# A change to a kernel

A Trainium2 kernel in Tile for eight cores. Each change is traced through the code before it is run; then its result is given, and at the end why.

## The inputs

From the reference program:

~~~python
D_MODEL = 1024
BATCH = 1
SEQ = 512
DEPTH = 2
EXPAND = 2
BRANCH = EXPAND * D_MODEL
N_HEADS = 16
QK_HALF = 64
V_DIM = 2 * QK_HALF
QK_WIDTH = N_HEADS * 2 * QK_HALF
N_MIXERS = 2
CHUNK = 128
SGU_GROUPS = 16
SGU_GROUP_DIM = BRANCH // SGU_GROUPS
N_BUCKETS = 32
MAX_DISTANCE = 128
Q_BLOCK = 128
EPS = 1e-6
N_ATTN = (DEPTH + 1) // 2
N_SGU = DEPTH // 2
kernel_name = "hybrid_diffattn_chunked_sgu"
_drawn_inputs = setup_float32
def setup_float32(seed: int = 0) -> dict:
    key = jax.random.key(0)
    ks = jax.random.split(key, 17)
    f32 = jnp.float32
    n = lambda k, shape, s: jax.random.normal(k, shape, f32) * s
    return {
        "x": n(ks[0], (BATCH, SEQ, D_MODEL), 1.0),
        "rel_bias": n(ks[1], (N_BUCKETS, N_HEADS), 0.5),
        "attn_norm": 1.0 + n(ks[2], (N_ATTN, D_MODEL), 0.02),
        "attn_w_in": n(ks[3], (N_ATTN, D_MODEL, 2 * QK_WIDTH + 2 * BRANCH), D_MODEL ** -0.5),
        "attn_lam_q1": n(ks[4], (N_ATTN, QK_HALF), 0.1),
        "attn_lam_k1": n(ks[5], (N_ATTN, QK_HALF), 0.1),
        "attn_lam_q2": n(ks[6], (N_ATTN, QK_HALF), 0.1),
        "attn_lam_k2": n(ks[7], (N_ATTN, QK_HALF), 0.1),
        "attn_subln": 1.0 + n(ks[8], (N_ATTN, V_DIM), 0.02),
        "attn_w_out": n(ks[9], (N_ATTN, BRANCH, D_MODEL), BRANCH ** -0.5),
        "sgu_norm": 1.0 + n(ks[10], (N_SGU, D_MODEL), 0.02),
        "sgu_w_in": n(ks[11], (N_SGU, D_MODEL, 3 * BRANCH), D_MODEL ** -0.5),
        "sgu_v_norm": 1.0 + n(ks[12], (N_SGU, BRANCH), 0.02),
        "sgu_w_s": n(ks[13], (N_SGU, SGU_GROUPS, CHUNK, CHUNK), CHUNK ** -0.5),
        "sgu_b_s": 1.0 + n(ks[14], (N_SGU, SGU_GROUPS, CHUNK), 0.02),
        "sgu_w_out": n(ks[15], (N_SGU, BRANCH, D_MODEL), BRANCH ** -0.5),
        "final_norm": 1.0 + n(ks[16], (D_MODEL,), 0.02),
    }
def setup_float32(seed=0):
    import zlib
    import numpy as np
    out = dict(_drawn_inputs(seed))
    spreads = {}
    factors = {'attn_lam_k1': 3.421,
     'attn_lam_q2': 3.625,
     'attn_subln': 5.257,
     'sgu_norm': 3.438,
     'sgu_v_norm': 8.0,
     'sgu_b_s': 6.214,
     'final_norm': 2.856}
    for name, (base, spread) in spreads.items():
        noise = np.random.default_rng([zlib.crc32(name.encode()), seed]).standard_normal(out[name].shape)
        drawn = base * np.exp(spread * noise) if base else spread * noise
        out[name] = __import__('jax').numpy.asarray(drawn.astype(out[name].dtype))
    for name, factor in factors.items():
        out[name] = (out[name] * factor).astype(out[name].dtype)
    return out
def setup_inputs():
    return {k: jnp.asarray(v).astype(jnp.bfloat16) for k, v in setup_float32(0).items()}
~~~

## The kernel

This version passes the check below.

~~~python
import math
import numpy as np
import concourse.bass as bass
from concourse import mybir
from concourse.libnrt import PhysicalAddress, get_dma_mask_from_physical, logical_to_physical_core_id
AF = mybir.ActivationFunctionType
OP = mybir.AluOpType
AX = mybir.AxisListType
BF = mybir.dt.bfloat16
F32 = mybir.dt.float32
CORE = ("core_a", "core_b", "hbm")
ALL = [list(range(8))]
EPS = 1e-6
def input_shard_spec():
    return {
        "rel_bias": (None, CORE),
        "sgu_v_norm": (None, CORE),
        "sgu_w_s": (None, CORE, None, None),
        "sgu_b_s": (None, CORE, None),
    }
def _bucket(n):
    if n < 16:
        return n
    big = 16 + int(np.float32(np.log(np.float32(n) / np.float32(16))) / np.float32(math.log(8.0)) * np.float32(16))
    return min(big, 31)
def kernel(tc, ins, outs):
    nc = tc.nc
    V, S, G, T, SP = nc.vector, nc.scalar, nc.gpsimd, nc.tensor, nc.sync
    import ml_dtypes
    cst = np.zeros((128, 384), np.float32)
    cst[:, 0:128] = np.eye(128)
    cst[:, 128:256] = np.eye(128)[::-1]
    cst[:, 256:384] = np.triu(np.ones((128, 128)))
    oh = np.zeros((33, 640), np.float32)
    for j in range(640):
        n = 511 - j
        if n >= 0:
            oh[_bucket(n), j] = 1.0
        else:
            oh[32, j] = 1.0
    cst_d = nc.inline_tensor(cst.astype(ml_dtypes.bfloat16), name="cst_tab")
    oh_d = nc.inline_tensor(oh.astype(ml_dtypes.bfloat16), name="oh_tab")
    rb_d = nc.dram_tensor("rb_scratch", [2, 640], BF)
    I32 = mybir.dt.int32
    lam_init = 0.8 - 0.6 * math.exp(0.0)
    with tc.sbuf_pool(name="sb", bufs=1) as sb, tc.sbuf_pool(name="wk", bufs=3) as wk, \
         tc.psum_pool(name="ps", bufs=8) as psp:
        def t(name, shape, dt=BF):
            return sb.tile(shape, dt, name=name)
        def ps(name, shape, dt=F32, tag="P"):
            return psp.tile(shape, dt, name=name, tag=tag, bufs={"P": 3, "S": 3, "O": 2}[tag])
        yA = [t(f"yA{h}", [128, 8, 64]) for h in range(2)]
        hA = [t(f"hA{i}", [128, 2, 8, 64]) for i in range(4)]
        vss = t("vss", [128, 8, 4], F32)
        R2 = t("R2", [128, 8, 64])
        zA = [t(f"zA{h}", [128, 8, 64]) for h in range(2)]
        fin_all = t("fin_all", [64, 8, 1024])
        shared = [*yA, *hA, R2, vss, *zA, fin_all]
        with tc.collective(replica_groups=ALL, shared_outs=[s[:] for s in shared], sems=14) as cc, \
                tc.manual_schedule():
            sem = iter(cc.sems)
            def a2a(dst, src):
                s = next(sem)
                inc = cc.remote_dma_broadcast_einops(dst[:], src, remote_sem=s, rearrange="R p (S f) -> S p R f")
                cc.wait_inc(s, inc, acquire=[dst[:]])
            def ag(dst, src, pat="R p f -> S p R f"):
                s = next(sem)
                inc = cc.remote_dma_broadcast_einops(dst[:], src, remote_sem=s, repeat=pat)
                cc.wait_inc(s, inc, acquire=[dst[:]])
            def after(d, other):
                tc.add_manual_dep(d.ins, other.ins.name, mybir.DependencyInfo(
                    mybir.DependencyClass.Sync, mybir.DependencyReason.DATA), reason="keep the link free")
            xs = sb.tile([128, 4, 1024], BF, name="xs", tag="xs")
            C = t("C", [128, 384])
            ident, Jm, triT = C[:, 0:128], C[:, 128:256], C[:, 256:384]
            ohs = t("ohs", [33, 640])
            tab = t("tab", [33, 2])
            grow = t("grow", [27, 128])
            lv = t("lv", [1, 4, 64])
            warmt = t("warmt", [128, 128])
            jkt = t("jkt", [128, 1024])
            dex = t("dex", [128, 1], F32)
            dsq = t("dsq", [128, 1], F32)
            V.memset(warmt[:], 0.0)
            V.memset(tab[32:33, :], -1e30)
            Gx = t("Gx", [128, 1024])
            gsrc = ins["attn_norm"][0:1, :]
            SP.dma_start(out=Gx[:], in_=bass.AP(gsrc.tensor, gsrc.offset, [[0, 128], [1, 1024]]))
            SP.dma_start(out=C[:], in_=cst_d[:])
            for i in range(3):
                (SP if i == 2 else S).dma_start(out=xs[:, i, :], in_=ins["x"][0, i * 128:(i + 1) * 128, :])
            S.activation(dex[:], warmt[:, 0:1], AF.Tanh)
            SP.dma_start(out=ohs[:], in_=oh_d[:])
            SP.dma_start(out=tab[0:32, :], in_=ins["rel_bias"][:, :])
            pid = SP.partition_id()
            for i, nm_ in enumerate(["attn_lam_q1", "attn_lam_q2", "attn_lam_k1", "attn_lam_k2"]):
                G.dma_start(out=lv[:, i, :], in_=ins[nm_][:, :])
            ones = t("ones", [128, 128])
            G.memset(ones[:], 1.0)
            onef = t("onef", [128, 128], F32)
            G.memset(onef[:], 1.0)
            epst = t("epst", [128, 1], F32)
            G.memset(epst[:], EPS)
            exps = t("exps", [128, 4, 4], F32)
            for i, e in enumerate((-0.5, 0.5, -1.0, -2.0)):
                G.memset(exps[:, i, :], e)
            ptmp = t("ptmp", [128, 4], F32)
            bsr = t("bsr", [128, 256])
            G.memset(bsr[:], 0.0)
            halfs = t("halfs", [128, 128])
            G.memset(halfs[:], 0.5)
            def gpow(out, in_, add, e):
                p, n = in_.shape[0], in_.shape[1]
                if add is not None:
                    G.tensor_scalar(ptmp[0:p, 0:n], in_, add, None, OP.add)
                    in_ = ptmp[0:p, 0:n]
                G.tensor_tensor(out, in_, exps[0:p, (-0.5, 0.5, -1.0, -2.0).index(e), 0:n], OP.pow)
            wi = ins["attn_w_in"][0].rearrange("(k p) (s c) -> p k s c", p=128, c=256)
            w = sb.tile([128, 4, 8, 256], BF, name="w", tag="w")
            def load_w(s, a, b):
                return SP.dma_start(out=w[:, s, a:b, :], in_=wi[:, a:b, bass.ds(pid + 8 * s, 1), :])
            wl = [load_w(0, 0, 4), load_w(0, 4, 8)]
            SP.dma_start(out=xs[:, 3, :], in_=ins["x"][0, 384:512, :])
            for s_ in range(1, 4):
                for a_ in (0, 4):
                    wl.append(load_w(s_, a_, a_ + 4))
                    if s_ > 1 or a_:
                        after(wl[-1], wl[-3])
            def warm(n):
                wt_ = ps("warm", [128, 128])
                for _ in range(n):
                    T.matmul(wt_[:], warmt[:], warmt[:], start=True, stop=True)
            warm(34)
            rsb = t("rsb", [2, 640])
            gc = t("gc", [128, 27], F32)
            Gb = t("Gb", [128, 2, 512])
            hT = t("hT", [128, 8, 512])
            hG = t("hG", [128, 8, 512])
            ss = t("ss", [128, 4], F32)
            jkv = t("jkv", [128, 1024])
            rs = t("rs", [128, 4], F32)
            dR = t("dR", [128, 4, 128], F32)
            tps = {}
            def xg_(i):
                return hT[:, 2 * i:2 * i + 2, :].rearrange("p k f -> p (k f)")
            def gmul(i):
                V.tensor_tensor(xg_(i), xs[:, i, :], Gx[:], OP.mult)
            def square(i):
                S.activation(jkt[:], xs[:, i, :], AF.Square, scale=1.0 / 32, accum_out=ss[:, i:i + 1])
            def turn(i):
                for hf in range(2):
                    tps[i, hf] = tp = ps("tp", [128, 4, 128], BF, tag="PS"[hf])
                    for k in range(4):
                        T.transpose(tp[:, k, :], xg_(i)[:, (hf * 4 + k) * 128:(hf * 4 + k + 1) * 128], ident)
            def turned(i, hf):
                dst = hG[:, hf * 4:hf * 4 + 4, i * 128:(i + 1) * 128]
                if hf == 0 or i == 3:
                    V.tensor_copy(dst, tps[i, hf][:])
                else:
                    S.activation(dst, tps[i, hf][:], AF.Copy)
            def rstd(a, b):
                gpow(rs[:, a:b], ss[:, a:b], EPS, -0.5)
                for i in range(a, b):
                    V.tensor_scalar(dR[:, i, :], ident, rs[:, i:i + 1], None, OP.mult)
            square(0)
            gmul(0)
            turn(0)
            gmul(1)
            turned(0, 0)
            turned(0, 1)
            turn(1)
            gmul(2)
            turned(1, 0)
            turned(1, 1)
            V.tensor_tensor_reduce(jkv[:], xs[:, 1, :], xs[:, 1, :], 1.0 / 1024, 0.0, OP.mult, OP.add, ss[:, 1:2])
            qT = [t(f"qT{h}", [128, 512]) for h in range(2)]
            kT = [t(f"kT{h}", [128, 512]) for h in range(2)]
            vs = t("vs", [128, 4, 256])
            sg = t("sg", [128, 4, 256])
            R = t("R", [128, 512], F32)
            pq = [ps("pj", [128, 512]) for h in range(2)]
            def qproj(r, kh):
                for h in range(2):
                    for k in range(kh * 4, kh * 4 + 4):
                        T.matmul(pq[h][:, r:r + 256], w[:, 0, k, h * 128:(h + 1) * 128], hG[:, k, r:r + 256],
                                 start=(k == 0), stop=(k == 7))
            def kproj(h):
                pj = ps("pj", [128, 512])
                for k in range(8):
                    T.matmul(pj[:], w[:, 1, k, h * 128:(h + 1) * 128], hG[:, k, :], start=(k == 0), stop=(k == 7))
                return pj
            def qe(h):
                V.scalar_tensor_tensor(qT[h][:], pq[h][:], 0.125, R[:], OP.mult, OP.mult)
            def ke(h, pj):
                V.tensor_tensor(kT[h][:], pj[:], R[:], OP.mult)
            pvs = {}
            def proj_n(s_, b):
                pvs[s_, b] = pj = ps("pjv", [128, 256])
                for k in range(8):
                    T.matmul(pj[:], hG[:, k, b * 128:(b + 1) * 128], w[:, s_, k, :], start=(k == 0), stop=(k == 7))
            def v_(b):
                S.activation(vs[:, b, :], pvs[2, b][:], AF.Copy, scale=rs[:, b:b + 1])
            def gate(b):
                th = wk.tile([128, 256], F32, name="th", bufs=2)
                S.activation(th[:], pvs[3, b][:], AF.Tanh, scale=hrs[:, b:b + 1])
                V.scalar_tensor_tensor(sg[:, b, :], th[:], 1.0, pvs[3, b][:], OP.add, OP.mult)
            nm = t("nm", [128, 2, 4, 2], F32)
            ll = t("ll", [128, 2, 4, 2], F32)
            rl = t("rl", [128, 2, 4], F32)
            sps_, Ps, sSs, dgs, pts, aTs, ops = {}, {}, {}, {}, {}, {}, {}
            def SC(h, i):
                n = (i + 1) * 128
                for f in range(2):
                    sps_[h, i, f] = sp = ps("sp", [128, 512], tag="S")
                    lo, hi = 64 * f, 64 * f + 64
                    T.matmul(sp[:, 0:n], qT[h][lo:hi, i * 128:(i + 1) * 128], kT[h][lo:hi, 0:n], start=True, stop=True)
            def MX(h, i):
                n = (i + 1) * 128
                for f in range(2):
                    sSs[h, i, f] = sS = wk.tile([128, 512], F32, name="sS", bufs=4)
                    V.tensor_tensor_reduce(sS[:, 0:n], sps_[h, i, f][:, 0:n], Gb[:, h, 512 - n:512], -1.0, 3e38,
                                           OP.add, OP.min, nm[:, h, i, f:f + 1])
            def EX(h, i):
                n = (i + 1) * 128
                Ps[h, i] = P = wk.tile([128, 2, n], BF, name=f"P{i}", bufs=2)
                for f in range(2):
                    S.activation(P[:, f, 0:n], sSs[h, i, f][:, 0:n], AF.Exp, scale=-1.0, bias=nm[:, h, i, f:f + 1],
                                 accum_out=ll[:, h, i, f:f + 1])
            def CF(h, i, eng):
                l1, l2 = ll[:, h, i, 0:1], ll[:, h, i, 1:2]
                dgs[h, i] = dg = wk.tile([128, 128], BF, name="dg", bufs=4)
                V.reciprocal(rl[:, h, i:i + 1], l2)
                eng.tensor_scalar(dg[:], idn[:], rl[:, h, i:i + 1], l1, OP.mult, OP.mult)
            def PT(h, i):
                P, dg = Ps[h, i], dgs[h, i]
                pts[h, i] = pt = ps("pt", [128, 512], tag="S" if (h, i) == (1, 2) else "P")
                for j in range(i + 1):
                    T.matmul(pt[:, j * 128:(j + 1) * 128], P[:, 0, j * 128:(j + 1) * 128], ident, start=True, stop=False)
                    T.matmul(pt[:, j * 128:(j + 1) * 128], P[:, 1, j * 128:(j + 1) * 128], dg[:], start=False, stop=True)
            def EV(h, i, eng):
                n = (i + 1) * 128
                aTs[h, i] = aT = wk.tile([128, 512], BF, name="aT", bufs=4)
                if eng is S:
                    S.activation(aT[:, 0:n], pts[h, i][:, 0:n], AF.Copy)
                else:
                    V.tensor_copy(aT[:, 0:n], pts[h, i][:, 0:n])
            def PT10():
                pts[1, 1] = pt = ps("pt", [128, 512])
                for i, c in ((1, 0), (0, 256)):
                    P, dg = Ps[1, i], dgs[1, i]
                    for j in range(i + 1):
                        o = pt[:, c + j * 128:c + j * 128 + 128]
                        T.matmul(o, P[:, 0, j * 128:(j + 1) * 128], ident, start=True, stop=False)
                        T.matmul(o, P[:, 1, j * 128:(j + 1) * 128], dg[:], start=False, stop=True)
            def EV10():
                aT = wk.tile([128, 512], BF, name="aT", bufs=4)
                V.tensor_copy(aT[:, 0:384], pts[1, 1][:, 0:384])
                aTs[1, 1], aTs[1, 0] = aT[:, 0:256], aT[:, 256:384]
            def AV(h, i):
                ot = ps("o", [128, 128], tag="S" if (h, i) in ((0, 0), (1, 3), (1, 0)) else "O")
                ops[h, i] = o = ot[:]
                for j in range(i + 1):
                    T.matmul(o, aTs[h, i][:, j * 128:(j + 1) * 128], vs[:, j, h * 128:(h + 1) * 128],
                             start=(j == 0), stop=(j == i))
            def bias1(h):
                l1 = ll[:, h, :, 0]
                V.tensor_tensor(B1[:, h, :], l1, l1, OP.mult)
                V.tensor_tensor(B1[:, h, :], B1[:, h, :], ems[:], OP.mult)
            def SQ(h, i):
                S.activation(jkt[:, 0:128], ops[h, i], AF.Square, scale=sms[:, i:i + 1], accum_out=oss[:, h, i:i + 1])
            def RS(h, a, b, eng):
                eng.tensor_tensor(orr[:, h, a:b], oss[:, h, a:b], B1[:, h, a:b], OP.add)
                gpow(orr[:, h, a:b], orr[:, h, a:b], None, -0.5)
            oss = t("oss", [128, 2, 4], F32)
            orr = t("orr", [128, 2, 4], F32)
            B1 = t("B1", [128, 2, 4], F32)
            yT = [t(f"yT{h}", [128, 512]) for h in range(2)]
            ys = {}
            def Y(h, i):
                y = wk.tile([128, 128], BF, name="y", bufs=4)
                V.scalar_tensor_tensor(y[:], ops[h, i], orr[:, h, i:i + 1],
                                       sg[:, i, h * 128:(h + 1) * 128], OP.mult, OP.mult)
                ys[h, i] = y
            def YT(h, i, eng):
                yp = ps("yp", [128, 256], BF)
                for j in range(2):
                    T.transpose(yp[:, j * 128:j * 128 + 128], ys[h, i + j][:], ident)
                out = yT[h][:, i * 128:i * 128 + 256]
                if eng is S:
                    return S.activation(out, yp[:], AF.Copy, scale=gsub[:])
                return V.tensor_scalar(out, yp[:], gsub[:], None, OP.mult)
            qproj(0, 0)
            turn(2)
            turned(2, 0)
            gmul(3)
            square(2)
            turned(2, 1)
            for a, b in ((0, 512), (512, 640)):
                rp = ps("rp", [2, 512], tag="O")
                T.matmul(rp[:, 0:b - a], tab[:, :], ohs[:, a:b], start=True, stop=True)
                S.activation(rsb[:, a:b], rp[:, 0:b - a], AF.Copy)
            for h in range(2):
                src = rsb[h:h + 1, :]
                G.dma_start(out=Gb[:, h, :], in_=bass.AP(src.tensor, src.offset + 127, [list(src.ap[0]), [-1, 128], [1, 512]]))
            turn(3)
            turned(3, 0)
            turned(3, 1)
            square(3)
            qproj(0, 1)
            rstd(0, 3)
            Rp = ps("Rp", [128, 512], tag="S")
            Rq = ps("Rq", [128, 128], tag="O")
            qproj(256, 0)
            rstd(3, 4)
            qproj(256, 1)
            for i in range(3):
                T.matmul(Rp[:, i * 128:(i + 1) * 128], onef[:], dR[:, i, :], start=True, stop=True)
            S.activation(R[:, 0:384], Rp[:, 0:384], AF.Copy)
            T.matmul(Rq[:], onef[:], dR[:, 3, :], start=True, stop=True)
            S.activation(R[:, 384:512], Rq[:], AF.Copy)
            for a, b, nm_ in ((8, 16, "sgu_norm"), (25, 27, "sgu_v_norm")):
                SP.dma_start(out=grow[a:b, :], in_=ins[nm_][0].rearrange("(k p) -> k p", p=128))
            SP.dma_start(out=grow[16:24, :], in_=ins["final_norm"].rearrange("(k p) -> k p", p=128))
            SP.dma_start(out=grow[24:25, :], in_=ins["attn_subln"][:, :])
            lp = t("lp", [1, 2, 64], F32)
            V.tensor_tensor(lp[:], lv[:, 0:2, :], lv[:, 2:4, :], OP.mult)
            ls = t("ls", [1, 2], F32)
            V.tensor_reduce(ls[:], lp[:], AX.X, OP.add)
            le = t("le", [1, 2], F32)
            S.activation(le[:], ls[:], AF.Exp)
            nl1 = t("nl1", [1, 1], F32)
            G.tensor_tensor(nl1[:], le[:, 1:2], le[:, 0:1], OP.subtract)
            G.tensor_scalar(nl1[:], nl1[:], -lam_init, None, OP.add)
            hrs = t("hrs", [128, 4], F32)
            G.tensor_scalar(hrs[:], rs[:], 0.5, None, OP.mult)
            ms = t("ms", [128, 4], F32)
            G.tensor_scalar(ms[:], ss[:], EPS, 1.0 / 128, OP.add, OP.mult)
            ems = t("ems", [128, 4], F32)
            G.tensor_scalar(ems[:], ms[:], 128 * EPS, None, OP.mult)
            sms = t("sms", [128, 4], F32)
            gpow(sms[:], ms[:], None, 0.5)
            for r in range(1, 6):
                G.memset(fin_all[:, r, :], 0.0)
            qe(0)
            pk0 = kproj(0)
            ke(0, pk0)
            qe(1)
            proj_n(2, 0)
            SC(0, 3)
            v_(0)
            MX(0, 3)
            EX(0, 3)
            nlp = ps("nlp", [128, 1], tag="O")
            T.matmul(nlp[:], onef[0:1, :], nl1[:], start=True, stop=True)
            pk1 = kproj(1)
            SC(0, 2)
            nlam = t("nlam", [128, 1], F32)
            V.tensor_copy(nlam[:], nlp[:])
            idn = t("idn", [128, 128], F32)
            V.tensor_scalar(idn[:], ident, nlam[:], None, OP.mult)
            MX(0, 2)
            EX(0, 2)
            proj_n(2, 1)
            SC(0, 1)
            CF(0, 3, G)
            ke(1, pk1)
            MX(0, 1)
            v_(1)
            EX(0, 1)
            proj_n(2, 2)
            SC(0, 0)
            PT(0, 3)
            v_(2)
            CF(0, 2, G)
            MX(0, 0)
            EV(0, 3, S)
            EX(0, 0)
            proj_n(2, 3)
            for r in range(6, 8):
                G.memset(fin_all[:, r, :], 0.0)
            SC(1, 3)
            PT(0, 2)
            CF(0, 1, G)
            MX(1, 3)
            EV(0, 2, V)
            v_(3)
            EX(1, 3)
            gp2 = ps("gps2", [128, 27], BF, tag="O")
            T.transpose(gp2[:], grow[:], ident[0:27, 0:27])
            V.tensor_copy(gc[:, 8:27], gp2[:, 8:27])
            gsub = t("gsub", [128, 1], F32)
            G.tensor_scalar(gsub[:], gc[:, 24:25], 0.5 * (1.0 - lam_init), None, OP.mult)
            proj_n(3, 3)
            AV(0, 3)
            SC(1, 2)
            PT(0, 1)
            CF(0, 0, G)
            bias1(0)
            MX(1, 2)
            EV(0, 1, V)
            gate(3)
            SQ(0, 3)
            RS(0, 3, 4, G)
            EX(1, 2)
            proj_n(3, 2)
            AV(0, 2)
            SC(1, 1)
            PT(0, 0)
            CF(1, 3, G)
            MX(1, 1)
            Y(0, 3)
            EV(0, 0, V)
            gate(2)
            SQ(0, 2)
            RS(0, 2, 3, G)
            EX(1, 1)
            proj_n(3, 1)
            AV(0, 1)
            SC(1, 0)
            AV(0, 0)
            CF(1, 2, G)
            MX(1, 0)
            Y(0, 2)
            SQ(0, 1)
            SQ(0, 0)
            PT(1, 3)
            RS(0, 0, 2, G)
            CF(1, 1, G)
            EV(1, 3, V)
            gate(1)
            EX(1, 0)
            proj_n(3, 0)
            PT(1, 2)
            CF(1, 0, G)
            AV(1, 3)
            Y(0, 1)
            gate(0)
            EV(1, 2, S)
            YTa = YT(0, 2, S)
            PT10()
            Y(0, 0)
            AV(1, 2)
            SQ(1, 3)
            yt0 = YT(0, 0, S)
            a2a(yA[0], yT[0][:])
            EV10()
            bias1(1)
            SQ(1, 2)
            RS(1, 2, 4, V)
            AV(1, 1)
            AV(1, 0)
            SQ(1, 1)
            SQ(1, 0)
            RS(1, 0, 2, V)
            xm = t("xm", [64, 1024])
            SP.dma_start(out=xm[:], in_=ins["x"][0].rearrange("(r p) d -> p r d", p=64)[:, bass.ds(pid, 1), :])
            woh = [t(f"wo{h}", [128, 8, 1024]) for h in range(2)]
            wod = ins["attn_w_out"][0].rearrange("(r h p) d -> p r h d", p=128, h=2)
            bulk = []
            def blk(out, in_, gate_on=None, free=False):
                d = SP.dma_start(out=out, in_=in_)
                if gate_on is None and free:
                    pass
                elif len(bulk) >= 2:
                    after(d, bulk[-2])
                if gate_on is not None:
                    after(d, gate_on)
                bulk.append(d)
            for h in range(2):
                for q in range(4):
                    blk(woh[h][:, q * 2:q * 2 + 2, :], wod[:, q * 2:q * 2 + 2, h, :], free=True)
            wsr = t("wsr", [128, 2, 128])
            SP.dma_start(out=wsr[:], in_=ins["sgu_w_s"][0].rearrange("g t s -> t g s"))
            SP.dma_start(out=bsr[0:1, :], in_=ins["sgu_b_s"][:, :, :].rearrange("o g t -> o (g t)"))
            GV = t("GV", [128, 256])
            vsrc = ins["sgu_v_norm"][0:1, :]
            SP.dma_start(out=GV[:], in_=bass.AP(vsrc.tensor, vsrc.offset, [[0, 128], [1, 256]]))
            si = ins["sgu_w_in"][0].rearrange("(k p) (s c) -> p k s c", p=128, c=256)
            w2 = t("w2", [128, 3, 8, 256])
            for s in (1, 2, 0):
                blk(w2[:, s, :, :], si[:, :, bass.ds(pid + 8 * s, 1), :], free=True)
            wph = [t("wp0", [128, 8, 1024]), sb.tile([128, 8, 1024], BF, name="wp1", tag="w")]
            wpd = ins["sgu_w_out"][0].rearrange("(r h p) d -> p r h d", p=128, h=2)
            def wpq(q, gate_on=None):
                blk(wph[q // 4][:, q % 4 * 2:q % 4 * 2 + 2, :], wpd[:, q % 4 * 2:q % 4 * 2 + 2, q // 4, :], gate_on)
            wpq(0, yt0)
            def outproj(wt, act, h, evac, parts=2, then={}):
                m = 8 // parts
                for hf in range(parts):
                    acc = ps("acc", [128, m * 64])
                    for o in range(m):
                        oc = hf * m + o
                        for r in range(8):
                            T.matmul(acc[:, o * 64:(o + 1) * 64], wt[h][:, r, oc * 128:(oc + 1) * 128], act[:, r, :],
                                     start=(r == 0), stop=(r == 7))
                    evac(hf, acc)
                    if hf in then:
                        then[hf]()
            xT = t("xT", [128, 512])
            xp = ps("xp", [128, 512], BF)
            for k in range(8):
                T.transpose(xp[:, k * 64:(k + 1) * 64], xm[:, k * 128:(k + 1) * 128], ident[0:64, 0:64])
            S.activation(xT[:], xp[:], AF.Copy)
            wT = t("wT", [128, 2, 128])
            wtp = ps("wtp", [128, 2, 128], BF)
            for g in range(2):
                T.transpose(wtp[:, g, :], wsr[:, g, :], ident)
            V.tensor_tensor(wT[:], wtp[:], triT.unsqueeze(1).broadcast_to([128, 2, 128]), OP.mult)
            Gs = t("Gs", [128, 8, 64])
            Gf = t("Gf", [128, 8, 64])
            X3 = sb.tile([128, 4, 512], F32, name="X3", tag="xs")
            x1p, x1, xg = X3[:, 0, :], X3[:, 1, :], X3[:, 2, :]
            def half(x, hf):
                return x[:, hf * 256:hf * 256 + 256]
            def qtr(x, q):
                return x[:, q * 128:q * 128 + 128]
            def ev0(hf, acc):
                V.tensor_tensor(qtr(x1p, hf), acc[:], qtr(xT, hf), OP.add)
            def tail1a():
                Y(1, 3)
                Y(1, 2)
                YT(1, 2, S)
            def tail1b():
                Y(1, 1)
                Y(1, 0)
                yt1 = YT(1, 0, V)
                a2a(yA[1], yT[1][:])
                wpq(1, yt1)
            outproj(woh, yA[0], 0, ev0, 4, {0: tail1a, 2: tail1b})
            V.tensor_copy(Gs[:], gc[:, 8:16].unsqueeze(2).broadcast_to([128, 8, 64]))
            V.tensor_copy(Gf[:], gc[:, 16:24].unsqueeze(2).broadcast_to([128, 8, 64]))
            Gsf, Gff = Gs[:].rearrange("p k f -> p (k f)"), Gf[:].rearrange("p k f -> p (k f)")
            sq = t("sq", [128, 512])
            S.activation(dsq[:], onef[:, 0:1], AF.Sqrt)
            h2 = t("h2", [128, 8, 64])
            h2f = h2[:].rearrange("p k f -> p (k f)")
            def ev1(q, acc):
                V.tensor_tensor(qtr(x1, q), acc[:], qtr(x1p, q), OP.add)
                V.tensor_tensor(qtr(h2f, q), qtr(x1, q), qtr(Gsf, q), OP.mult)
                S.activation(qtr(sq, q), qtr(x1, q), AF.Square)
                ag(hA[q], h2[:, q * 2:q * 2 + 2, :], "R p k f -> S p k R f")
            outproj(woh, yA[1], 1, ev1, 4)
            sps = ps("sps", [128, 64], tag="O")
            for k in range(8):
                T.matmul(sps[:], ones[:], sq[:, k * 64:(k + 1) * 64], start=(k == 0), stop=(k == 7))
            r1f = t("r1f", [128, 64], F32)
            S.activation(r1f[:], sps[:], AF.Sqrt, scale=1.0 / 1024, bias=epst[:])
            r1g = t("r1g", [128, 64])
            with nc.allow_low_precision("row scale of a bf16 operand"):
                V.reciprocal(r1g[:], r1f[:])
            ag(R2, r1g[:])
            S.activation(dex[:], r1f[:, 0:1], AF.Tanh)
            R2f = R2[:].rearrange("p r f -> p (r f)")
            def hsl(k, r0, r1):
                return hA[k // 2][:, k % 2, r0:r1, :].rearrange("p r f -> p (r f)")
            vr = t("vr", [128, 4, 256])
            vsum = t("vsum", [128, 4], F32)
            vps = [ps("vp", [128, 256], tag="PPPS"[b]) for b in range(4)]
            arrived = None
            e2 = t("e2", [128, 4], F32)
            for k0 in range(0, 8, 2):
                if k0 == 6:
                    rsn = ps("rsn", [128, 4], tag="O")
                    for b in range(4):
                        T.matmul(rsn[:, b:b + 1], R2f[0:1, b * 128:(b + 1) * 128], ones[0:1, 0:1], start=True, stop=True)
                    S.activation(e2[:], rsn[:], AF.Copy)
                    gpow(e2[:], e2[:], None, -2.0)
                    G.tensor_scalar(e2[:], e2[:], 4 * EPS, None, OP.mult)
                for b in range(4):
                    for k in range(k0, k0 + 2):
                        mm = T.matmul(vps[b][:], hsl(k, 2 * b, 2 * b + 2), w2[:, 1, k, :], start=(k == 0), stop=(k == 7))
                        if k0 == 2 and arrived is None:
                            arrived = mm
            hN = hT
            for i in range(4):
                V.tensor_tensor(hN[:, 2 * i:2 * i + 2, :], hA[i][:].rearrange("p k r f -> p k (r f)"),
                                R2f.unsqueeze(1).broadcast_to([128, 2, 512]), OP.mult)
            for b in range(4):
                S.activation(jkt[:, 0:256], vps[b][:], AF.Square, accum_out=vsum[:, b:b + 1])
                V.tensor_tensor(vr[:, b, :], vps[b][:], GV[:], OP.mult)
            ag(vss, vsum[:])
            wpq(2, arrived)
            for q in range(3, 8):
                wpq(q)
            zT = [t(f"zT{g}", [128, 512]) for g in range(2)]
            def gate2(g, finish=True):
                gp = ps("gp", [128, 512], tag="O")
                for k in range(8):
                    T.matmul(gp[:], w2[:, 2, k, g * 128:(g + 1) * 128], hN[:, k, :], start=(k == 0), stop=(k == 7))
                th = wk.tile([128, 512], F32, name="th2", tag="sS", bufs=4)
                S.activation(th[:], gp[:], AF.Tanh, scale=0.5)
                return gate2m((th, gp)) if finish else (th, gp)
            def gate2m(tg):
                m = wk.tile([128, 512], BF, name="mm", bufs=2)
                V.scalar_tensor_tensor(m[:], tg[0][:], 1.0, tg[1][:], OP.add, OP.mult)
                return m
            def u_(g, evac):
                for hf in range(2):
                    up = ps("up", [128, 256], tag="S")
                    for k in range(8):
                        T.matmul(up[:], w2[:, 0, k, g * 128:(g + 1) * 128], hN[:, k, hf * 256:hf * 256 + 256],
                                 start=(k == 0), stop=(k == 7))
                    evac(hf, up)
            def mix(g):
                yp = ps("yps", [128, 4, 128])
                for b in range(4):
                    T.matmul(yp[:, b, :], halfs[:], bsr[:, g * 128:(g + 1) * 128], start=True, stop=False)
                    T.matmul(yp[:, b, :], vr[:, b, g * 128:(g + 1) * 128], wT[:, g, :], start=False, stop=True)
                return yp[:].rearrange("p b f -> p (b f)")
            tg = gate2(0, False)
            vst = t("vst", [128, 4], F32)
            V.tensor_reduce(vst[:], vss[:].rearrange("p r b -> p b r"), AX.X, OP.add)
            vrs = t("vrs", [128, 4], F32)
            V.scalar_tensor_tensor(vst[:], vst[:], 4.0 / 2048, e2[:], OP.mult, OP.add)
            gpow(vrs[:], vst[:], None, -0.5)
            mA = gate2m(tg)
            for b in range(4):
                V.tensor_scalar(vr[:, b, :], vr[:, b, :], vrs[:, b:b + 1], None, OP.mult)
            um = t("um", [128, 512])
            u_(0, lambda hf, up: V.tensor_tensor(half(um, hf), up[:], half(mA, hf), OP.mult))
            yb0 = mix(0)
            V.tensor_tensor(zT[0][:], yb0, um[:], OP.mult)
            a2a(zA[0], zT[0][:])
            yb1 = mix(1)
            mB = gate2(1)
            ym = t("ym", [128, 512])
            V.tensor_tensor(ym[:], yb1, mB[:], OP.mult)
            u_(1, lambda hf, up: V.tensor_tensor(half(zT[1], hf), up[:], half(ym, hf), OP.mult))
            a2a(zA[1], zT[1][:])
            x2p = x1p
            x2 = xg
            sq2, x2g = sq, t("x2g", [128, 512])
            outproj(wph, zA[0], 0, lambda hf, acc: V.tensor_tensor(half(x2p, hf), acc[:], half(x1, hf), OP.add))
            S.activation(dsq[:], onef[:, 0:1], AF.Sqrt)
            def ev3(q, acc):
                V.tensor_tensor(qtr(x2, q), acc[:], qtr(x2p, q), OP.add)
                S.activation(qtr(sq2, q), qtr(x2, q), AF.Square)
                V.tensor_tensor(qtr(x2g, q), qtr(x2, q), qtr(Gff, q), OP.mult)
            outproj(wph, zA[1], 1, ev3, 4)
            sp2 = ps("sp2", [64, 1])
            fps = []
            for hf in range(2):
                fp = ps("fp", [64, 512], BF)
                fps.append(fp)
                for k in range(4):
                    kk = hf * 4 + k
                    T.transpose(fp[:, k * 128:(k + 1) * 128], x2g[:, kk * 64:(kk + 1) * 64], ident)
                for k in range(4):
                    kk = hf * 4 + k
                    T.matmul(sp2[:], sq2[:, kk * 64:(kk + 1) * 64], ones[:, 0:1], start=(kk == 0), stop=(kk == 7))
            m3 = t("m3", [64, 1], F32)
            S.activation(m3[:], sp2[:], AF.Sqrt, scale=1.0 / 1024, bias=epst[0:64, :])
            r3 = t("r3", [64, 1], F32)
            V.reciprocal(r3[:], m3[:])
            fin = fin_all[:, 0, :]
            order = (0, 2, 1, 3)
            for c in order:
                src, dst = fps[c // 2][:, c % 2 * 256:c % 2 * 256 + 256], fin[:, c * 256:c * 256 + 256]
                if c // 2:
                    S.activation(dst, src, AF.Copy, scale=r3[:])
                else:
                    V.tensor_scalar(dst, src, r3[:], None, OP.mult)
            s_ = [next(sem) for _ in range(4)]
            for arm in tc.SwitchCoreId([mybir.EngineType.Pool], n=128):
                rank = arm.logical % 8
                phys = [logical_to_physical_core_id(arm.logical - rank + r, arm.node_id_4) for r in range(8)]
                masks = [get_dma_mask_from_physical(p, phys[0]) for p in phys]
                for c in order:
                    cs = slice(c * 256, c * 256 + 256)
                    if rank == 0:
                        cc.wait_inc(s_[c], sum(bin(m).count("1") for m in masks[1:]), acquire=[fin_all[:, 1:8, cs]])
                    else:
                        pa = PhysicalAddress.from_phys(phys[0], node_id=arm.node_id_4)
                        cc.remote_dma(fin_all[:, rank, cs], fin[:, cs], remote_sem=s_[c],
                                      pid=pa.pnc, routing_id=pa.rid, dma_engine_mask=masks[rank])
            for c in order:
                cs = slice(c * 256, c * 256 + 256)
                SP.dma_start(out=outs[0][0].rearrange("(r p) d -> p r d", p=64)[:, :, cs], in_=fin_all[:, :, cs])
~~~

## The check

Each version is built for the chip and then run in the instruction-level simulator with its race detector on. The run must end, and the outputs must be finite and agree with the reference within bounds. A version can fail by a data race, a semaphore race, a deadlock, NaN or inf, wrong values, a read of memory that it has not written, or a refusal by the build. The simulator fills memory that was never written with NaN and refuses most reads of bytes that still belong to an earlier tile. Tile gives a tile its slot at its first write; tiles of one tag take their slots in the order in which the code first writes them, while other ready work may be reordered; a deadlock over slots is found when the kernel is built. The race detector takes semaphore waits and drains, with what follows from them, as order. Queue order serves between TensorE's matmuls and transposes, except in the row-tile case below; on another engine it does not order a compute instruction's write after an earlier compute instruction's read, whatever the distance. It also counts as data races, when nothing orders them, two engines on one PSUM bank and 32-partition quadrant, reads included; two matmuls from different row tiles of one tiling mode into one bank and quadrant; and two Pool instructions in which different Q7 cores both read or both write the same 16 partitions, the cores being counted from each operand's start partition. A wait on an engine's compute instruction covers its earlier compute instructions. Most reads of SBUF or PSUM bytes last written under another tensor's name are refused, padding included.

## Change 1, to the kernel above

~~~diff
--- before.py
+++ after.py
@@ -282,7 +282,7 @@
                                        sg[:, i, h * 128:(h + 1) * 128], OP.mult, OP.mult)
                 ys[h, i] = y
             def YT(h, i, eng):
-                yp = ps("yp", [128, 256], BF)
+                yp = ps("yp", [128, 256], BF, tag="PS"[h])
                 for j in range(2):
                     T.transpose(yp[:, j * 128:j * 128 + 128], ys[h, i + j][:], ident)
                 out = yT[h][:, i * 128:i * 128 + 256]
@@ -438,19 +438,19 @@
             EV(1, 2, S)
             YTa = YT(0, 2, S)
             PT10()
+            bias1(1)
+            AV(1, 2)
+            EV10()
+            SQ(1, 3)
+            SQ(1, 2)
             Y(0, 0)
-            AV(1, 2)
-            SQ(1, 3)
-            yt0 = YT(0, 0, S)
-            a2a(yA[0], yT[0][:])
-            EV10()
-            bias1(1)
-            SQ(1, 2)
-            RS(1, 2, 4, V)
             AV(1, 1)
             AV(1, 0)
+            RS(1, 2, 4, V)
             SQ(1, 1)
             SQ(1, 0)
+            yt0 = YT(0, 0, V)
+            a2a(yA[0], yT[0][:])
             RS(1, 0, 2, V)
             xm = t("xm", [64, 1024])
             SP.dma_start(out=xm[:], in_=ins["x"][0].rearrange("(r p) d -> p r d", p=64)[:, bass.ds(pid, 1), :])
@@ -516,17 +516,16 @@
                 return x[:, q * 128:q * 128 + 128]
             def ev0(hf, acc):
                 V.tensor_tensor(qtr(x1p, hf), acc[:], qtr(xT, hf), OP.add)
-            def tail1a():
-                Y(1, 3)
-                Y(1, 2)
+            Y(1, 3)
+            Y(1, 2)
+            Y(1, 1)
+            Y(1, 0)
+            def tail1():
                 YT(1, 2, S)
-            def tail1b():
-                Y(1, 1)
-                Y(1, 0)
                 yt1 = YT(1, 0, V)
                 a2a(yA[1], yT[1][:])
                 wpq(1, yt1)
-            outproj(woh, yA[0], 0, ev0, 4, {0: tail1a, 2: tail1b})
+            outproj(woh, yA[0], 0, ev0, 4, {1: tail1})
             V.tensor_copy(Gs[:], gc[:, 8:16].unsqueeze(2).broadcast_to([128, 8, 64]))
             V.tensor_copy(Gf[:], gc[:, 16:24].unsqueeze(2).broadcast_to([128, 8, 64]))
             Gsf, Gff = Gs[:].rearrange("p k f -> p (k f)"), Gf[:].rearrange("p k f -> p (k f)")
@@ -540,17 +539,18 @@
                 S.activation(qtr(sq, q), qtr(x1, q), AF.Square)
                 ag(hA[q], h2[:, q * 2:q * 2 + 2, :], "R p k f -> S p k R f")
             outproj(woh, yA[1], 1, ev1, 4)
-            sps = ps("sps", [128, 64], tag="O")
-            for k in range(8):
-                T.matmul(sps[:], ones[:], sq[:, k * 64:(k + 1) * 64], start=(k == 0), stop=(k == 7))
-            r1f = t("r1f", [128, 64], F32)
-            S.activation(r1f[:], sps[:], AF.Sqrt, scale=1.0 / 1024, bias=epst[:])
-            r1g = t("r1g", [128, 64])
-            with nc.allow_low_precision("row scale of a bf16 operand"):
-                V.reciprocal(r1g[:], r1f[:])
-            ag(R2, r1g[:])
-            S.activation(dex[:], r1f[:, 0:1], AF.Tanh)
             R2f = R2[:].rearrange("p r f -> p (r f)")
+            def row_scale():
+                sps = ps("sps", [128, 64], tag="O")
+                for k in range(8):
+                    T.matmul(sps[:], ones[:], sq[:, k * 64:(k + 1) * 64], start=(k == 0), stop=(k == 7))
+                r1f = t("r1f", [128, 64], F32)
+                S.activation(r1f[:], sps[:], AF.Sqrt, scale=1.0 / 1024, bias=epst[:])
+                r1g = t("r1g", [128, 64])
+                with nc.allow_low_precision("row scale of a bf16 operand"):
+                    V.reciprocal(r1g[:], r1f[:])
+                ag(R2, r1g[:])
+                S.activation(dex[:], r1f[:, 0:1], AF.Tanh)
             def hsl(k, r0, r1):
                 return hA[k // 2][:, k % 2, r0:r1, :].rearrange("p r f -> p (r f)")
             vr = t("vr", [128, 4, 256])
@@ -559,18 +559,19 @@
             arrived = None
             e2 = t("e2", [128, 4], F32)
             for k0 in range(0, 8, 2):
-                if k0 == 6:
-                    rsn = ps("rsn", [128, 4], tag="O")
-                    for b in range(4):
-                        T.matmul(rsn[:, b:b + 1], R2f[0:1, b * 128:(b + 1) * 128], ones[0:1, 0:1], start=True, stop=True)
-                    S.activation(e2[:], rsn[:], AF.Copy)
-                    gpow(e2[:], e2[:], None, -2.0)
-                    G.tensor_scalar(e2[:], e2[:], 4 * EPS, None, OP.mult)
+                if k0 == 2:
+                    row_scale()
                 for b in range(4):
                     for k in range(k0, k0 + 2):
                         mm = T.matmul(vps[b][:], hsl(k, 2 * b, 2 * b + 2), w2[:, 1, k, :], start=(k == 0), stop=(k == 7))
                         if k0 == 2 and arrived is None:
                             arrived = mm
+            rsn = ps("rsn", [128, 4], tag="O")
+            for b in range(4):
+                T.matmul(rsn[:, b:b + 1], R2f[0:1, b * 128:(b + 1) * 128], ones[0:1, 0:1], start=True, stop=True)
+            S.activation(e2[:], rsn[:], AF.Copy)
+            gpow(e2[:], e2[:], None, -2.0)
+            G.tensor_scalar(e2[:], e2[:], 4 * EPS, None, OP.mult)
             hN = hT
             for i in range(4):
                 V.tensor_tensor(hN[:, 2 * i:2 * i + 2, :], hA[i][:].rearrange("p k r f -> p k (r f)"),
@@ -618,11 +619,12 @@
                 V.tensor_scalar(vr[:, b, :], vr[:, b, :], vrs[:, b:b + 1], None, OP.mult)
             um = t("um", [128, 512])
             u_(0, lambda hf, up: V.tensor_tensor(half(um, hf), up[:], half(mA, hf), OP.mult))
+            tg = gate2(1, False)
             yb0 = mix(0)
             V.tensor_tensor(zT[0][:], yb0, um[:], OP.mult)
             a2a(zA[0], zT[0][:])
+            mB = gate2m(tg)
             yb1 = mix(1)
-            mB = gate2(1)
             ym = t("ym", [128, 512])
             V.tensor_tensor(ym[:], yb1, mB[:], OP.mult)
             u_(1, lambda hf, up: V.tensor_tensor(half(zT[1], hf), up[:], half(ym, hf), OP.mult))
~~~

### Trace

1. The diff, in order.
 - `YT`: `yp` takes tag `"PS"[h]`, so P for h=0 (as before) and S for h=1.
 - Attention tail: `bias1(1)`, `AV(1,2)`, `EV10`, `SQ(1,2)`, `Y(0,0)` and `RS(1,2,4,V)` change places. `YT(0,0)` moves to VectorE, after `SQ(1,0)`, and its `a2a(yA[0])` moves with it.
 - `tail1a`/`tail1b`: the four `Y(1,·)` now precede `outproj`. One `tail1` runs after part 1.
 - `row_scale()`: `sps`, `r1f`, `r1g`, `ag(R2)` and the Tanh run at `k0 == 2`.
 - `rsn`/`e2` run after the whole `vps` loop.
 - `gate2(1, False)` moves ahead of `mix(0)`; its `gate2m` comes after the `zA[0]` send.

2. Tag S, three slots (call them a, b, c). Can a first write wait on a reader that is queued behind it?
 - The sequence is `sp(1,0,0)`=a, `sp(1,0,1)`=b, `o(0,0)`=c, `pt(1,2)`=a, `o(1,3)`=b, `o(1,0)`=c, `yp(1,2)`=a, `yp(1,0)`=b, `vp[3]`=c.
 - `pt(1,2)` and `o(1,3)` wait for `MX(1,0)`, which is earlier in the code. `o(1,0)` needs `o(0,0)` released by its last reader, `Y(0,0)`. The new order has `Y(0,0)`, then `AV(1,1)`, then `AV(1,0)`, so the reader comes first.
 - `yp(1,2)` needs `EV(1,2,S)`, which is done. `yp(1,0)` needs `Y(1,3)`, which stands before `tail1`. `vp[3]` needs `Y(1,0)`, also earlier.
 - A free pool in place of rotation only relaxes these waits.

3. Tag P, three slots.
 - `pjv(3,1)`=a, `pt(1,3)`=b, `pjv(3,0)`=c, `yp(0,2)`=a, `pt10`=b, `yp(0,0)`=c, `xp`=a, `wtp`=b, first `acc`=c.
 - The releases are `gate(1)`, `EV(1,3)`, `gate(0)`, `YTa`, `EV10` and `YT(0,0,V)`, each ahead of the write that needs it.
 - The four `acc` tiles are followed by `vp[0..2]`, which hold all three slots until the Square and GV multiply. Does anything inside the loop ask for a P slot? `row_scale` uses `tag="O"`, and no other PSUM tile is made there.

4. Tag O, two slots.
 - `o(0,2)`, `o(0,1)`, `o(1,2)`, `o(1,1)`, `sps`, `rsn`, `gp0`, `gp1`.
 - `AV(1,2)` needs `Y(0,2)`; `AV(1,1)` needs `Y(0,1)`. Both are earlier.
 - `sps` and `rsn` need `Y(1,2)` and `Y(1,1)`, now before `outproj`. `gp0` needs the Sqrt read of `sps`.
 - `gp1` needs the Copy of `rsn`, or under a free pool whichever slot is free. `gp0` is finished by `mA = gate2m(tg)` ahead of `u_(0)`. So no TensorE instruction waits on something behind it.

5. Engine queues in the attention tail. Is there a cycle across them?
 - VectorE: `bias1(1)`, `EV10`, `Y(0,0)`, the `RS(1,2,4)` add, the `YT(0,0)` evacuation, the `RS(1,0,2)` add.
 - TensorE: `YTa`, `PT10`, `AV(1,2)`, `AV(1,1)`, `AV(1,0)`, then the `YT(0,0)` transposes.
 - ScalarE: `YTa`, `SQ(1,3)`, `SQ(1,2)`, `SQ(1,1)`, `SQ(1,0)`.
 - The `RS(1,2,4)` add waits for `SQ(1,2)`, which waits for `AV(1,2)`, which needs `EV(1,2,S)`; nothing later on VectorE feeds it. `YT(0,0)` needs `AV(1,0)` ahead of it on TensorE, and that needs only `EV10`.
 - The queue order makes no ring.

6. Are the moved reads fed? `bias1(1)` reads `ll[:, 1, :, 0]` for all four blocks. The last write is `EX(1,0)`, placed above `proj_n(3,0)`, and `ems` is long written. `RS(1,2,4,V)` reads `B1[:,1,2:4]`, written by `bias1(1)`, and `oss[:,1,2:4]`, written by `SQ(1,2)` and `SQ(1,3)`. `Y(1,·)` reads `orr` after both `RS` calls. Each value has its writer first.

7. Ring `y`, `bufs=4`. `Y(0,3)`, `Y(0,2)`, `Y(0,1)`, `Y(0,0)` fill slots 0 to 3. `Y(1,3)` and `Y(1,2)` reuse 0 and 1 after the `YTa` transposes. `Y(1,1)` and `Y(1,0)` reuse 2 and 3 after the `YT(0,0)` transposes. With all four `Y(1,·)` before `tail1`, exactly four are live. Ring `aT`: `EV10` takes the slot of `aT(0,1)`, last read by `AV(0,1)`.

8. Operands of the moved `YT(0,0, V)`. It is a VectorE `tensor_scalar` from one PSUM input in bf16 into SBUF, scaled by `gsub[:]`. The Trainium skill's PSUM page lets VectorE read PSUM in any dtype at element alignment; only writes have the 4-byte rule. The form matches `YT(1,0, V)`, and it returns an instruction, so `wpq(0, yt0)` can depend on it. The bf16 transposes have unit step and an even 128 columns on aligned words, as the same page requires.

9. Could `wpq(0, yt0)` or `wpq(1, yt1)` on the SP queue lock up? Everything `yt0` needs was loaded well before. `yt1` is met in `tail1` after part 1 of `outproj`, whose `woh` loads precede `wpq(0)` on SP. `yt1` needs no later SP transfer.

10. Semaphores: the order of `next(sem)` is yA0, yA1, hA0 to hA3, R2, vss, zA0, zA1, then four for the end: 2+4+1+1+2+4 = 14 = `sems=14`. `row_scale` is called once, so no semaphore is shared by two streams, and every core follows the same order.

11. `row_scale` now sits behind the k0=0 matmuls, which wait for `hA[0]`. Could one core's `ag(R2)` be needed for another's `hA[0]`? All four `ag(hA[q])` are issued in `ev1`, before the loop, and need only VectorE results. So `hA[0]` arrives without R2. First trip: `vps` partials on k=0,1. Second: `sps` in its own O bank, then k=2,3, with `arrived` set there. Last: k=6,7, no `rsn`. The open accumulation groups of `vps` lie in other banks, so `sps` with `start=True` clears none of their bits.

12. Reads of R2 and `e2`: the `rsn` matmuls and the `hN` multiplies follow `row_scale`, whose `ag` acquires R2. `e2` is written by the Copy, then by the two Pool steps, before `vst` reads it. ScalarE takes the `rsn` Copy ahead of the Squares, and TensorE has nothing blocking `rsn`.

13. `gate2(1, False)`: `th2` takes another `sS` slot out of four, and `mm` has two slots for `mA` and `mB`. The lambda reads `mA`, not the rebound `tg`. `mB` is formed before `ym` uses it, with the same arithmetic as before.

14. Weighing: no slot, bank, semaphore or value fault was found, and no SBUF tile is added. The riskiest change is `yp` for h=1 in tag S, needing `o(1,3)`'s slot. It is closed by `Y(1, 3)` standing before `outproj(woh, yA[0], 0, ev0, 4, {1: tail1})`. The wait placement inside `cc.wait_inc` is not printed. The forecast is that the version passes.

Verdict before the run: it passes the check (chance of passing: 88 in 100).

### Result

The version passed the check.

## Why change 1 passed

A near version read memory that it had not written, or went out of bounds:

~~~text
concourse.bass_interp.WorkerFailure: Worker process crashed during simulation: 1 (exit code 1), 2 (exit code 1), 3 (exit code 1), 5 (exit code 1), 7 (exit code 1)
Worker 1 raised RuntimeError: Attempt to read data for sbuf tensor R2_110 (id: 13) accessed memory that's uninitialized
(The other workers' errors are in this exception's `raised`, and on stderr.)
~~~

From that version to this one:

~~~diff
--- before.py
+++ after.py
@@ -567,10 +567,10 @@
                         if k0 == 2 and arrived is None:
                             arrived = mm
-                rsn = ps("rsn", [128, 4], tag="O")
-                for b in range(4):
-                    T.matmul(rsn[:, b:b + 1], R2f[0:1, b * 128:(b + 1) * 128], ones[0:1, 0:1], start=True, stop=True)
-                S.activation(e2[:], rsn[:], AF.Copy)
-                gpow(e2[:], e2[:], None, -2.0)
-                G.tensor_scalar(e2[:], e2[:], 4 * EPS, None, OP.mult)
+            rsn = ps("rsn", [128, 4], tag="O")
+            for b in range(4):
+                T.matmul(rsn[:, b:b + 1], R2f[0:1, b * 128:(b + 1) * 128], ones[0:1, 0:1], start=True, stop=True)
+            S.activation(e2[:], rsn[:], AF.Copy)
+            gpow(e2[:], e2[:], None, -2.0)
+            G.tensor_scalar(e2[:], e2[:], 4 * EPS, None, OP.mult)
             hN = hT
             for i in range(4):
~~~

The easiest place to break was the read of `R2` for `e2`. The change moves `ag(R2, r1g[:])` into `row_scale()`, which runs only `if k0 == 2`. The settled rule on `cc.wait_inc` decides the case: it executes nothing by default, and this core's later reads and writes of the `acquire=` buffer wait for the count. A read of `R2f` placed before that call has nothing to wait for. Here the `rsn` block stands after the whole `for k0` loop, so its four matmuls follow `row_scale()` and wait for `R2`. The `hN` multiplies also follow it.

The near version had the same block indented into the loop body, after the `for b` matmuls. On the first trip, `k0 == 0`, the `rsn` matmuls read `R2f[0:1, ...]` before `row_scale()` had been called on that core. This core had then announced no push of `R2`. The message fits: a read of "sbuf tensor R2_110" that is "uninitialized". It names the tensor, not the instruction; the `rsn` matmul is the reader, because it is the only reader of `R2` in the lines that differ, and the other readers, the `hN` multiplies, stand after the call in both versions.

In the kernel before the change, `ag(R2, r1g[:])` stood ahead of the loop and `rsn` ran at `k0 == 6`.

On a chip. No chip run of this version is shown, and a pass in the simulator leaves that open.

The trace in hindsight. Step 12 decided it: "the `rsn` matmuls and the `hN` multiplies follow `row_scale`, whose `ag` acquires R2". Step 11 had placed `row_scale` on the second trip and noted "no `rsn`" on the last. Step 14 named the `yp` slot as the riskiest change; the near version shows the place of `rsn` was at least as delicate.

Step 3 is false: "The four `acc` tiles are followed by `vp[0..2]`". `outproj` is called twice with 4 parts before the loop, so eight `acc` tiles come first; the slots still release in order.

Step 5 says of `AV(1,0)` "that needs only `EV10`"; under the rotation that step 2 assumed, its first write would also wait for `Y(0,0)` to release the slot of `o(0,0)`. `Y(0,0)` stands earlier in the code, so there is still no ring.

Step 14 left open how `cc.wait_inc` places its wait; the settled rule answers that, and the run agrees.

To carry over. When a broadcast is moved into one trip of a loop, check that every read of its destination stands after that trip in the code, since a read placed before the announcing call gets no wait.
